# A change to a kernel

A Trainium2 kernel in raw Bass. Each change is traced through the code before it is run; then its result is given, and at the end why.

## The inputs

From the reference program:

~~~python
D_MODEL = 1024
BATCH = 1
SEQ = 512
DEPTH = 1
CHUNK = 64
ROPE_THETA = 10000.0
RMS_EPS = 1e-6
NEG_INF = -1e30
A_HEADS = 8
A_HEAD_DIM = 64
A_WIDTH = A_HEADS * A_HEAD_DIM
IDX_HEADS = 8
IDX_DIM = 64
IDX_ROPE_DIM = 32
TOPK_MAX = 256
SPARSE_Q_BLOCK = 32
B_HEADS = 8
B_NOPE_DIM = 64
B_ROPE_DIM = 32
B_QK_DIM = B_NOPE_DIM + B_ROPE_DIM
B_V_DIM = 64
B_WIDTH = B_HEADS * B_V_DIM
Q_LORA = 384
KV_LORA = 256
DENSE_Q_BLOCK = 128
D_MIX = A_WIDTH + B_WIDTH
IN_SPLITS = (A_WIDTH, A_WIDTH, A_WIDTH, A_WIDTH, IDX_HEADS * IDX_DIM, IDX_DIM, IDX_HEADS,
             Q_LORA, KV_LORA, B_ROPE_DIM, B_WIDTH)
D_IN = 4 * A_WIDTH + IDX_HEADS * IDX_DIM + IDX_DIM + IDX_HEADS + Q_LORA + KV_LORA + B_ROPE_DIM + B_WIDTH
DEPTH_2 = 4
N_MIXERS = 3
BLOCK = 128
N_BUCKETS = 32
MAX_DISTANCE = 128
N_BIAS_CH = 16
DA_HEADS = 8
DA_QK_DIM = 64
DA_V_DIM = 2 * DA_QK_DIM
SB_HEADS = 16
SB_DIM = D_MODEL // SB_HEADS
SW_Q_HEADS = 16
SW_KV_HEADS = 4
SW_DIM = 64
SW_WINDOW = 128
D_FF = 2752
def setup_inputs(seed=0):
    out = dict(first_inputs(seed))
    for name, value in second_inputs(seed + 1).items():
        if name != "x":
            out[name + "_2"] = value
    return out
def setup_inputs(seed=0):
    import zlib
    import numpy as np
    out = dict(_drawn_inputs(seed))
    spreads = {}
    factors = {'norm_gain': 3.956,
     'a_q_norm': 8.0,
     'a_k_norm': 8.0,
     'b_q_latent_norm': 8.0,
     'b_kv_latent_norm': 8.0,
     'b_q_norm': 8.0,
     'b_k_norm': 8.0,
     'sw_sinks_2': 64.0,
     'rel_bias_2': 2.798,
     'attn_norm_2': 8.0,
     'ffn_norm_2': 8.0,
     'da_lambda_2': 8.0,
     'da_subln_2': 8.0,
     'sw_w_qkv_2': 5.435,
     'ffn_conv_b_2': 8.0}
    for name, (base, spread) in spreads.items():
        noise = np.random.default_rng([zlib.crc32(name.encode()), seed]).standard_normal(out[name].shape)
        drawn = base * np.exp(spread * noise) if base else spread * noise
        out[name] = __import__('jax').numpy.asarray(drawn.astype(out[name].dtype))
    for name, factor in factors.items():
        out[name] = (out[name] * factor).astype(out[name].dtype)
    return out
~~~

## The kernel

This version passes the check below. Parts that the changes do not touch are left out, as marked.

~~~python
from contextlib import ExitStack, contextmanager
import math
import numpy as np
import concourse.bass as bass
from concourse import mybir
F32 = mybir.dt.float32
F32R = mybir.dt.float32r
ALU = mybir.AluOpType
ACT = mybir.ActivationFunctionType
AX = mybir.AxisListType
P = 128
S = 512
D = 1024
KT = D // P
TT = S // P
CHUNK = 64
EPS = 1e-6
BIG = 1e30
# ... lines 19 to 26 left out
F_TILES = 22
DOWN_K = (8, 8, 6)
UP_PIECES = F_TILES
# ... lines 30 to 32 left out
BLOCK_OFF = (0, 128, 384, 768)
PACKED = 1280
BAND_OFF = (0, 128, 384, 640)
CAUSAL = [(0, P * (i + 1)) for i in range(TT)]
# ... lines 37 to 41 left out
MIXER = ("diff", "stick", "window", "diff")
C_NORM0 = 0
# ... lines 44 to 59 left out
class Stage:
    def __init__(self, base, totals):
        self.base, self.totals = base, totals
    def at(self, name, k):
        return self.base.get(name, 0) + k
    def slot(self, name, k, n):
        return (self.base.get(name, 0) + k) % n
# ... lines 67 to 79 left out
UNITS_WINDOW = unit_order(16, 1, lambda h: 0, False)
# ... lines 81 to 87 stand in the diff
    def attn(heads, units, outs, **extra):
        t = {"unit_ready": units, "unit_taken": units, "rl_ready": heads, "normed": heads * TT,
             "turned": heads, "at_ready": heads, "pv_done": heads, "oh_ready": outs, "ol_ready": outs}
        t.update(extra)
# ... lines 92 to 102 stand in the diff
            ("latent", linear(3, 5 + 16, ct_hi=5, ssv_ready=2, ssl_ready=2, ssy_ready=2)),
# ... lines 104 to 122 stand in the diff
                 (f"up{l}", linear(UP_PIECES, 2 * UP_PIECES, conv_cols=UP_PIECES, tap2=2 * UP_PIECES,
                                   tap1=2 * UP_PIECES, tap0=2 * UP_PIECES, silu=UP_PIECES, hid=UP_PIECES,
# ... lines 125 to 127 left out
    stages, at = {}, {}
    for name, totals in plan:
# ... lines 130 to 133 left out
class Memory:
    def __init__(self, nc, ctx):
# ... lines 136 to 140 left out
        self.raw = [self.keep(f"raw{i}", [P, 2048]) for i in range(2)]
        self.whi = [self.keep(f"whi{i}", [P, 2048], F32R) for i in range(2)]
# ... lines 143 to 148 stand in the diff
        self.y = self.keep("y", [P, S])
        self.rtok = self.keep("rtok", [P, TT])
# ... lines 151 to 158 left out
        self.sq = self.at("sq", [P, 2, S], sq_at)
# ... lines 160 to 171 left out
        self.gate = self.at("gate", [P, KT, S], o + 32768)
# ... lines 173 to 214 left out
        self.qT = self.at("qT", [P, KT, S], o)
        self.kT = self.at("kT", [P, KT, S], o + 16384)
        self.v = self.at("v", [P, TT, D], o + 32768)
        self.e_s = [self.at(f"e_s{i}", [P, PACKED], o + 49152 + 5120 * i) for i in range(2)]
        self.e = [[self.at(f"e{i}{j}", [P, PACKED], o + 49152 + 10240 * i + 5120 * j) for j in range(2)]
                  for i in range(2)]
# ... lines 221 to 232 stand in the diff
        self.at_w = [self.at(f"at_w{i}", [P, 896], o + 35840 + 3584 * i) for i in range(2)]
        self.wbias = self.at("wbias", [P, N_CH, 256], o + 43008)
        self.ow_l = self.at("ow_l", [P, KT, S], o + 59392, F32R)
        self.oh = self.at("oh", [P, KT, S], o, F32R)
        self.ol = self.at("ol", [P, KT, S], o + 16384, F32R)
# ... lines 238 to 245 left out
        self.ring = [psum(f"ring{i}", 512) for i in range(4)]
# ... lines 247 to 255 left out
    def at(self, name, shape, offset, dt=F32):
        self.place[name] = offset
        return self.nc.alloc_sbuf_tensor_at(name, shape, dt, offset=offset)
    def keep(self, name, shape, dt=F32):
        size = 4 * int(np.prod(shape[1:]))
        t = self.at(name, shape, self.top, dt)
        self.top += -(-size // 32) * 32
        return t
# ... lines 264 to 269 left out
def three_passes(pe, out, w_hi, w_lo, x_hi, x_lo, first, last, weights_stationary=True):
# ... lines 271 to 274 left out
        ins = pe.matmul(out, stationary, moving, start=first and n == 0, stop=last and n == 2)
    return ins
def tensor_program(pe, m, st, plan):
    def wait_piece(b, k):
        pe.wait_ge(m["lo_done"], b.at("piece", k) + 1)
# ... lines 280 to 292 stand in the diff
    def token_piece(b, i, j):
        wait_piece(b, i + j)
        slot = b.slot("piece", j, 2)
        for half in range(2):
            wait_unit_free(b, 2 * i + 2 * j + half)
            out = m.ring[b.slot("unit_ready", 2 * j + half, 4)]
            for t in range(2 * half, 2 * half + 2):
                for k in range(KT):
                    w = slice(k * 256, (k + 1) * 256)
                    tok = slice(t * P, (t + 1) * P)
                    ins = three_passes(pe, out[:, (t % 2) * 256:(t % 2 + 1) * 256], m.whi[slot][:, w],
                                       m.wlo[slot][:, w], m.xh[:, k, tok], m.xl[:, k, tok],
# ... lines 305 to 335 stand in the diff
                token_piece(b, 2 * n, j)
        token_piece(b, 0, 10)
    def index(b):
        n = 0
        def turn(src):
# ... lines 341 to 344 left out
            ins.then_inc(m["unit_ready"], 1)
# ... lines 346 to 349 left out
        for f in range(4):
# ... lines 351 to 353 left out
            for hh in range(2):
                part = slice(64 * hh, 64 * hh + 64)
# ... lines 356 to 420 left out
        half = lambda h: slice(64 * (h % 2), 64 * (h % 2) + 64)
# ... lines 422 to 425 left out
    def latent(b):
# ... lines 427 to 435 left out
        for j in range(3):
            wait_piece(b, j)
            slot = b.slot("piece", j, 2)
# ... lines 439 to 451 left out
    def attn_b(b):
# ... lines 453 to 458 left out
        half = lambda h: slice(64 * (h % 2), 64 * (h % 2) + 64)
        pe.wait_ge(m["qkb_ready"], 1)
        soft_attention(b, 8, UNITS_B, lambda h, j: m.qp[h % 2][0:B_QK, :], lambda h, j: m.kp[h % 2][0:B_QK, :],
                       1, prep, lambda h: m.e_b[h % 2], CAUSAL, CAUSAL_TURN,
# ... lines 463 to 470 stand in the diff
                wait_piece(b, i * len(parts) + j)
                slot = b.slot("piece", j, 2)
                for half in range(2):
                    if c == 0:
                        wait_unit_free(b, 2 * i + 2 * g + half)
                    out = m.ring[b.slot("unit_ready", 2 * g + half, 4)][:]
# ... lines 477 to 482 stand in the diff
                        ins.then_inc(m["unit_ready"], 1)
                if c < len(parts) - 1:
# ... lines 485 to 505 stand in the diff
    def attn_diff(b):
        half = lambda j: slice(64 * j, 64 * j + 64)
# ... lines 508 to 511 left out
        soft_attention(b, 8, UNITS_DIFF, lambda h, j: m.qT[half(j), h, :], lambda h, j: m.kT[half(j), h, :],
                       2, lambda h: [], lambda h: m.e[h % 2][0], CAUSAL, CAUSAL_TURN,
                       causal_pv(b, lambda h: m.aT[h % 2], lambda h, kk: m.v[:, kk, P * h:P * h + P],
                                 lambda h: m.out[:], wait_out), True)
# ... lines 516 to 521 stand in the diff
        pv = causal_pv(b, lambda h: m.aT[h % 2], lambda h, kk: m.v[:, kk, 64 * h:64 * h + 64],
                       lambda h: m.out[half(h), :], wait_out)
# ... lines 524 to 539 stand in the diff
    def attn_window(b):
        half = lambda h: slice(64 * (h % 2), 64 * (h % 2) + 64)
        pe.wait_ge(m["unit_taken"], b.at("unit_taken", 0))
        def pv(h):
            if h % 2 == 0 and h >= 2:
                pe.wait_ge(m["ol_ready"], b.at("ol_ready", h // 2))
# ... lines 546 to 550 left out
            ins.then_inc(m["pv_done"], 1)
# ... lines 552 to 568 stand in the diff
            w_in(b)
# ... lines 570 to 576 left out
            attn_b(b)
# ... lines 578 to 591 stand in the diff
    with pool.Fori(0, n_pieces // 2) as n:
        for slot in range(2):
            pool.wait_ge(m["hi_done"], 2 * n + slot + 1)
            pool.tensor_tensor(m.wlo[slot][:], m.raw[slot][:], m.whi[slot][:].bitcast(F32),
                               ALU.subtract).then_inc(m["lo_done"], 1)
def sync_program(sp, m, d, n_pieces, st, finish):
    for q in range(4):
        sp.dma_start(m.h[:, 2 * q:2 * q + 2, :], d["x"][:, 2 * q:2 * q + 2, :]).then_inc(m[f"x_landed{q}"], 16)
        if q == 0:
            sp.dma_start(m.cols[:], d["cols"]).then_inc(m["cols_landed"], 16)
    for slot in range(2):
# ... lines 603 to 609 left out
    sp.dma_start(m.sinks[:], bass.AP(tensor=rows2.tensor, offset=0, ap=[[0, P], [1, N_CH]])).then_inc(m["consts"], 16)
    sp.dma_start(rearranged(m.lam_in, "p a b c -> p (a b c)"),
                 bass.AP(tensor=rows2.tensor, offset=N_CH, ap=[[0, P], [1, 512]])).then_inc(m["consts"], 16)
# ... lines 613 to 616 left out
        for slot in range(2):
# ... lines 618 to 620 left out
N_CONSTS = 9 * 16
def scalar_program(act, m, d, st, plan, n_pieces):
    def split_hi(b, n, j):
        p = b.at("piece", 0) + j
        if p >= n_pieces:
            return
        act.wait_ge(m[f"raw{p % 2}"], 16 * (p // 2 + 1) + 16 * n)
        act.activation(m.whi[p % 2][:], m.raw[p % 2][:], ACT.Copy).then_inc(m["hi_done"], 1)
    def after_piece(b, n, j):
        act.wait_ge(m["unit_ready"], b.at("unit_ready", 4 * n + 2 * j + 2))
        split_hi(b, n, j + 2)
    def split_x(b, k, gain):
# ... lines 633 to 650 stand in the diff
        act.wait_ge(m["var_ready"], b.at("var_ready", 1))
        act.activation(m.y[:], m.var[:], ACT.Ln).then_inc(m["lnv_ready"], 1)
        act.wait_ge(m["lnv_ready"], b.at("lnv_ready", 1))
        act.activation(m.y[:], m.y[:], ACT.Exp, scale=-0.5).then_inc(m["rs_ready"], 1)
    def gates(b):
        for j in range(4):
            after_piece(b, 0, j)
            for u in (2 * j, 2 * j + 1):
                act.wait_ge(m["unit_taken"], b.at("unit_taken", u + 1))
                act.activation(m.gate[:, u, :], m.gate[:, u, :], ACT.Silu).then_inc(m["gate_ready"], 1)
# ... lines 661 to 665 left out
        act.activation(y, y, ACT.Exp, scale=-0.5).then_inc(m["ssy_ready"], 1)
# ... lines 667 to 694 left out
    def take_turned(b, h, at_of, width):
        act.wait_ge(m["turned"], b.at("turned", h + 1))
        if h >= 2:
            act.wait_ge(m["pv_done"], b.at("pv_done", h - 1))
        act.activation(at_of(h)[:, 0:width], m.turn[:, 0:width], ACT.Copy).then_inc(m["at_ready"], 1)
# ... lines 700 to 709 left out
    def attn_diff(b, layer):
        scale = 1.0 - lambda_init(layer)
# ... lines 712 to 720 left out
        for s in range(8 + 5):
# ... lines 722 to 733 left out
            if 3 <= s < 11:
                h = s - 3
                act.wait_ge(m["unit_taken"], b.at("unit_taken", UNITS_DIFF[("sum", h)] + 1))
                act.activation(m.ov[h % 2][:], m.ov[h % 2][:], ACT.Ln).then_inc(m["oln_ready"], 1)
                act.wait_ge(m["oln_ready"], b.at("oln_ready", h + 1))
                act.activation(m.ov[h % 2][:], m.ov[h % 2][:], ACT.Exp, scale=-0.5).then_inc(m["ors_ready"], 1)
            if 4 <= s < 12:
                h = s - 4
                act.wait_ge(m["on_ready"], b.at("on_ready", h + 1))
# ... lines 743 to 777 stand in the diff
        for q in range(4):
# ... lines 779 to 781 left out
        for s in range(16 + 2):
            if s < 16:
                exps(b, UNITS_WINDOW, s, 1, lambda s, j: m.e_w[s % 2], BAND_W, BAND_OFF)
                act.activation(m.lsink[:, s % 2, :], m.nmax[:, s % 2, 0, :], ACT.Exp,
                               bias=m.sinks[:, s:s + 1]).then_inc(m["sunk"], 1)
            if 1 <= s < 17:
                take_turned(b, s - 1, lambda h: m.at_w[h % 2], 896)
            if s >= 3 and s % 2:
                f = (s - 3) // 2
# ... lines 791 to 796 stand in the diff
                if c < parts - 1:
                    act.wait_ge(m["part_used"], b.at("part_used", g * (parts - 1) + c + 1))
                else:
                    act.wait_ge(m["unit_ready"], b.at("unit_ready", 2 * g + 2))
# ... lines 801 to 806 left out
    def qkv(b, pieces):
        if pieces % 4:
            for j in range(pieces):
                after_piece(b, 0, j)
            return
        with act.Fori(0, pieces // 2) as n:
# ... lines 813 to 818 stand in the diff
                act.wait_ge(m["conv_cols"], b.at("conv_cols", 2 * n + j + 1))
                for g in range(2):
                    k = 4 * n + 2 * j + g
                    act.wait_ge(m["unit_taken"], b.at("unit_taken", k + 1))
                    act.activation(m.taps[j][g][:], m.u[g][:], ACT.Identity, scale=m.conv[j][:, 4 * g + 2:4 * g + 3],
                                   bias=m.conv[j][:, 4 * g + 3:4 * g + 4]).then_inc(m["tap2"], 1)
                act.wait_ge(m["tap0"], b.at("tap0", 4 * n + 2 * j + 1))
                act.activation(m.taps[j][0][:], m.taps[j][0][:], ACT.Silu).then_inc(m["silu"], 1)
# ... lines 827 to 860 left out
CAUSAL_W = [n for _, n in CAUSAL]
BAND_W = [n for _, n in BAND]
def vector_program(dve, m, st, plan):
# ... lines 864 to 874 left out
    def split_lo(b, k, gain):
# ... lines 876 to 894 stand in the diff
        chain(dve.memset(m.band[:], BIG))
        dve.wait_ge(m["diag_ready"], 2)
        dve.tensor_copy(m.band[:, P:2 * P], m.diag[:, 3 * P:S]).then_inc(m["diag_ready"], 1)
        dve.wait_ge(m["lam_exp"], 1)
        for slot, layer in enumerate(l for l in range(N_LAYERS) if MIXER[l] == "diff"):
            ins = dve.scalar_tensor_tensor(m.neg_lam[:, slot:slot + 1], m.lam_sum[:, 2 * slot + 1:2 * slot + 2],
# ... lines 901 to 908 stand in the diff
        dve.wait_ge(m["newton"], b.at("newton", 1))
        dve.tensor_tensor(m.r[:], m.r[:], m.y[:], ALU.mult).then_inc(m["newton"], 1)
# ... lines 911 to 920 stand in the diff
                dve.wait_ge(m["unit_ready"], b.at("unit_ready", 4 * n + j + 1))
# ... lines 922 to 928 stand in the diff
# ... lines 929 to 935 left out
    def group_rsqrt(b, k, groups, width):
        dve.tensor_scalar(m.ssv[:, 0:groups], m.ss[:, 0:groups], 1.0 / width, EPS, ALU.mult, ALU.add).then_inc(m["ssv_ready"], 1)
# ... lines 938 to 943 left out
    def group_norm(b, k, x, groups, width, gain, span=2048):
# ... lines 945 to 947 left out
        for g in range(0, groups, step):
            sq = m.tmp[:, 0:step * width].rearrange("p (g w) -> p g w", w=width)
# ... lines 950 to 1018 left out
            dve.tensor_copy(dst[:], ring(b, n)[:]).then_inc(m["unit_taken"], 1)
# ... lines 1020 to 1143 left out
    def attn_diff(b, layer):
        slot = MIXER[:layer].count("diff")
        scale = 1.0 - lambda_init(layer)
        e = lambda s, j: m.e[s % 2][j]
        for s in range(8 + 6):
# ... lines 1149 to 1188 left out
            if 5 <= s < 13:
                h = s - 5
                dve.wait_ge(m["oh_ready"], b.at("oh_ready", h + 1))
                dve.scalar_tensor_tensor(m.ol[:, h, :], m.ot[h % 4][:], scale, m.oh[:, h, :].bitcast(F32), ALU.mult,
# ... lines 1193 to 1222 stand in the diff
    def attn_window(b):
        e = lambda s, j: m.e_w[s % 2]
        dve.wait_ge(m["wbias_landed"], 64)
        for s in range(18):
# ... lines 1227 to 1229 left out
            if 1 <= s < 17:
# ... lines 1231 to 1233 left out
                dve.tensor_tensor(m.lsum[:, h % 2, 0, :], m.lsum[:, h % 2, 0, :], m.lsink[:, h % 2, :],
                                  ALU.add).then_inc(m["lsum"], 1)
# ... lines 1236 to 1239 left out
    def residual(b, gain):
        for k in range(KT + 1):
            if k < KT:
                wait_unit(b, k)
# ... lines 1244 to 1249 stand in the diff
                wait_unit(b, k)
                dve.scalar_tensor_tensor(m.qT[:, k, :], ring(b, k)[:], -0.125, m.r[:], ALU.mult,
                                         ALU.mult).then_inc(m["unit_taken"], 1)
            for k in range(8, 10):
                wait_unit(b, k)
                for g in range(2):
                    src = slice(64 * g, 64 * g + 64)
                    for to in range(2):
                        ins = dve.tensor_tensor(m.kd[64 * to:64 * to + 64, 2 * (k - 8) + g, :], ring(b, k)[src, :],
                                                m.r[src, :], ALU.mult)
                        if (g, to) != (1, 1):
# ... lines 1261 to 1266 stand in the diff
                                  ring(b, 10 + half)[:].rearrange("p (t c) -> p t c", t=2),
                                  rtok_spread(half, 256), ALU.mult).then_inc(m["unit_taken"], 1)
# ... lines 1269 to 1274 stand in the diff
                dve.wait_ge(m["unit_ready"], b.at("unit_ready", 4 * n + j + 1))
                dve.tensor_tensor(m.v[:, 2 * half:2 * half + 2, bass.ds(512 * n + (256 * (j // 2) - 2048), 256)],
                                  ring(b, j)[:].rearrange("p (t c) -> p t c", t=2),
                                  rtok_spread(half, 256), ALU.mult).then_inc(m["unit_taken"], 1)
    def up(b, layer):
        with dve.Fori(0, UP_PIECES // 2) as n:
            for j in range(2):
                t = 2 * n + j
                g0 = 2 * j
                col = bass.ds(16 * n + (C_CONV + 8 * (F_TILES * layer + j)), 8)
                dve.wait_ge(m["unit_ready"], b.at("unit_ready", 4 * n + g0 + 1))
                dve.tensor_scalar(m.conv[j][:], m.cols[:, col], 1.0, None, ALU.mult).then_inc(m["conv_cols"], 1)
                for g in range(2):
                    dve.wait_ge(m["unit_ready"], b.at("unit_ready", 4 * n + g0 + g + 1))
                    dve.tensor_tensor(m.u[g][:], ring(b, g0 + g)[:], m.r[:], ALU.mult).then_inc(m["unit_taken"], 1)
                dve.wait_ge(m["conv_cols"], b.at("conv_cols", t + 1))
                for g in range(2):
                    y = m.taps[j][g]
                    dve.wait_ge(m["tap2"], b.at("tap2", 4 * n + g0 + g + 1))
                    dve.scalar_tensor_tensor(y[:, 1:S], m.u[g][:, 0:S - 1], m.conv[j][:, 4 * g + 1:4 * g + 2], y[:, 1:S],
                                             ALU.mult, ALU.add).then_inc(m["tap1"], 1)
                for g in range(2):
                    y = m.taps[j][g]
                    dve.wait_ge(m["tap1"], b.at("tap1", 4 * n + g0 + g + 1))
                    dve.scalar_tensor_tensor(y[:, 2:S], m.u[g][:, 0:S - 2], m.conv[j][:, 4 * g:4 * g + 1], y[:, 2:S],
                                             ALU.mult, ALU.add).then_inc(m["tap0"], 1)
                dve.wait_ge(m["tap0"], b.at("tap0", 4 * n + g0 + 2))
                dve.wait_ge(m["silu"], b.at("silu", t + 1))
                y = m.taps[j][1]
                dve.tensor_tensor(y[:], m.taps[j][0][:], y[:], ALU.mult).then_inc(m["hid"], 1)
                dve.wait_ge(m["hid"], b.at("hid", t + 1))
                dst = bass.ds(t, 1)
                hh = m.hh[:, dst, :].rearrange("p a s -> p (a s)")
                dve.tensor_scalar(hh, y[:], 1.0, None, ALU.mult).then_inc(m["hh_ready"], 1)
                dve.wait_ge(m["hh_ready"], b.at("hh_ready", t + 1))
                dve.tensor_tensor(m.hl[:, dst, :].rearrange("p a s -> p (a s)"), y[:], hh.bitcast(F32),
                                  ALU.subtract).then_inc(m["hl_ready"], 1)
# ... lines 1312 to 1316 left out
    for name in plan:
        b = st[name]
        layer = int(name[-1]) if name[-1].isdigit() else None
# ... lines 1320 to 1326 stand in the diff
            w_in(b)
# ... lines 1328 to 1355 left out
def build(nc, d, out, stop=None):
    stages, totals = plan_stages()
    plan = list(stages)
    if stop:
        plan = plan[:plan.index(stop) + 1]
# ... lines 1361 to 1407 left out
        w, np.cumsum([512, 512, 512, 512, 512, 64, 8, Q_LORA, KV_LORA, B_ROPE]), axis=1)
    rest = np.concatenate([c_q[:, 256:], k_i, w_i, k_r, np.zeros((D, 24), w.dtype)], axis=1)
    out = column_pieces(g_a) + column_pieces(g_b)
    for part in (q_a, k_a, q_i, v_a, c_kv, c_q[:, :256], rest):
# ... lines 1412 to 1419 left out
        up, f = x["ffn_w_up_2"][l], x["ffn_w_up_2"].shape[2] // 2
# ... lines 1421 to 1436 left out
def column_vectors(x):
    tiles = lambda v: v.reshape(-1, P).T
    parts = [tiles(x["norm_gain"][0])]
# ... lines 1440 to 1449 left out
    return np.concatenate(parts, axis=1)
def rope_table(dims, theta=10000.0):
    half = dims // 2
# ... lines 1453 to 1455 left out
    return np.concatenate([cos, cos, sin], axis=1).reshape(TT, P, 3 * half).transpose(1, 0, 2).astype(np.float32)
# ... lines 1457 to 1463 left out
def shape_constants():
    i = np.arange(P)
    chunk = np.zeros((P, S), np.float32)
    chunk[:, 3 * P:] = np.where((i[None] // CHUNK) > (i[:, None] // CHUNK), BIG, 0.0)
# ... lines 1468 to 1474 stand in the diff
            "cols": column_vectors(x), "relb": x["rel_bias_2"],
# ... lines 1476 to 1488 left out
~~~

## The check

Each version is built for the chip and then run in the instruction-level simulator with its race detector on. The run must end, and the outputs must be finite and agree with the reference within bounds. A version can fail by a data race, a semaphore race, a deadlock, NaN or inf, wrong values, a read of memory that it has not written, or a refusal by the build. The simulator fills memory that was never written with NaN and refuses most reads of bytes that still belong to an earlier tile.

## Change 1, to the kernel above

~~~diff
--- before.py
+++ after.py
@@ -81,7 +81,7 @@
 def plan_stages():
     def residual(parts, last=False):
         t = {"piece": 4 * parts, "unit_ready": 8, "unit_taken": 8, "part_used": 4 * (parts - 1),
-             "sq_ready": KT, "sq_used": KT}
+             "sq_ready": KT, "sq_added": KT - 1}
         if not last:
             t.update({"xh_ready": KT, "xl_ready": KT})
         return t
@@ -92,11 +92,11 @@
         return t
     def linear(pieces, units, **extra):
         return {"piece": pieces, "unit_ready": units, "unit_taken": units, **extra}
-    norm = {"var_ready": 1, "lnv_ready": 1, "rs_ready": 1, "newton": 2, "r_ready": 1}
+    norm = {"sq_summed": 1, "var_ready": 1, "lnv_ready": 1, "rs_ready": 1, "newton": 2, "r_ready": 1}
     rtok = {"r_turned": 1, "rtok_ready": 1}
-    plan = [("first", {"xh_ready": KT, "xl_ready": KT, "sq_ready": KT, "sq_used": KT}),
-            ("norm_in", {**norm, **rtok}),
-            ("gates", linear(4, 8, gate_ready=8)),
+    plan = [("first", {"xh_ready": KT, "xl_ready": KT, "sq_ready": KT, "sq_added": KT - 1}),
+            ("norm_in", norm),
+            ("gates", linear(4, 8, gate_ready=8, **rtok)),
             ("w_in", linear(11, 22, ssv_ready=4, ssl_ready=4, ssy_ready=4)),
             ("index", {"unit_ready": 5 + 24, "unit_taken": 5 + 24}),
             ("attn_a", attn(8, len(UNITS_A), 4, exped=32, o_taken=4)),
@@ -104,19 +104,19 @@
             ("attn_b", attn(8, len(UNITS_B), 4, exped=32, o_taken=4)),
             ("w_out", residual(1))]
     for l in range(N_LAYERS):
-        plan.append((f"norm_a{l}", {**norm, **rtok}))
+        plan.append((f"norm_a{l}", norm))
         if MIXER[l] == "diff":
-            plan += [(f"qkv{l}", linear(12, 24)),
+            plan += [(f"qkv{l}", linear(12, 24, **rtok)),
                      (f"attn{l}", attn(8, len(UNITS_DIFF), 8, exped=64, c1_ready=8, e1_scaled=32, o_taken=8,
                                        osq_ready=8, oln_ready=8, ors_ready=8, on_ready=8))]
         elif MIXER[l] == "stick":
-            plan += [(f"qkv{l}", linear(12, 24)),
+            plan += [(f"qkv{l}", linear(12, 24, **rtok)),
                      (f"attn{l}", {"unit_ready": 64, "unit_taken": 64, "absed": 64, "expabs": 64,
-                                   "lned": 64, "sp_ready": 64, "sp_masked": 64, "scanned": 64,
-                                   "arg_ready": 64, "exped": 64, "turned": 16, "at_ready": 16,
+                                   "lned": 64, "sp_ready": 64, "scanned": 64,
+                                   "exped": 16, "turned": 16, "at_ready": 16,
                                    "pv_done": 16, "oh_ready": 8, "ol_ready": 8})]
         else:
-            plan += [(f"qkv{l}", linear(6, 12, k_copied=2)),
+            plan += [(f"qkv{l}", linear(6, 12, **rtok)),
                      (f"attn{l}", attn(16, len(UNITS_WINDOW), 8, exped=64, sunk=16, lsum=16))]
         plan += [(f"w_o{l}", residual(1)),
                  (f"norm_f{l}", dict(norm)),
@@ -143,6 +143,7 @@
         self.wlo = [self.keep(f"wlo{i}", [P, 2048], F32R) for i in range(2)]
         self.cols = self.keep("cols", [P, N_COLS])
         self.ident = self.keep("ident", [P, P])
+        self.ident_r = self.keep("ident_r", [P, P], F32R)
         self.ones = self.keep("ones", [P, P])
         self.r = self.keep("r", [P, S])
         self.var = self.keep("var", [P, S])
@@ -221,12 +222,11 @@
         self.aT = [self.at(f"aT{i}", [P, PACKED], o + 69632 + 5120 * i) for i in range(2)]
         self.toep = [self.at(f"toep{i}", [P, 2, S], o + 79872 + 4096 * i) for i in range(2)]
         self.ov = [self.at(f"ov{i}", [P, S], o + 88064 + 2048 * i) for i in range(2)]
-        self.sp = [self.at(f"sp{i}", [P, S], o + 79872 + 2048 * i) for i in range(2)]
-        self.sln = [self.at(f"sln{i}", [P, S], o + 83968 + 2048 * i) for i in range(2)]
-        self.scan = [self.at(f"scan{i}", [P, S], o + 88064 + 2048 * i) for i in range(2)]
+        self.sln = [self.at(f"sln{i}", [P, S], o + 79872 + 2048 * i) for i in range(4)]
+        self.scan = [self.at(f"scan{i}", [P, S], o + 88064 + 2048 * i) for i in range(4)]
         self.unit_row = self.at("unit_row", [P, S], o + 59392)
-        self.strict = self.at("strict", [P, P], o + 61440)
-        self.strict_neg = self.at("strict_neg", [P, P], o + 61952)
+        self.strict_neg = self.at("strict_neg", [P, P], o + 61440)
+        self.strict_add = self.at("strict_add", [P, P], o + 61952, F32R)
         self.kd = self.at("kd", [P, 4, S], o + 16384)
         self.v_w = self.at("v_w", [P, TT, 256], o + 24576)
         self.e_w = [self.at(f"e_w{i}", [P, 896], o + 28672 + 3584 * i) for i in range(2)]
@@ -280,13 +280,17 @@
     def wait_unit_free(b, k):
         if not isinstance(k, int) or b.at("unit_taken", k) >= 4:
             pe.wait_ge(m["unit_taken"], b.at("unit_taken", k) - 3)
-    def feature_piece(b, i, j, xs):
+    def feature_piece(b, i, j, xs, norm_of=None):
         wait_piece(b, i + j)
         slot = b.slot("piece", j, 2)
         for half in range(2):
             wait_unit_free(b, 2 * i + 2 * j + half)
             out = m.ring[b.slot("unit_ready", 2 * j + half, 4)][:]
+            if half == 1 and norm_of:
+                square_sum(norm_of)
             for k in range(KT):
+                if half == 0 and norm_of:
+                    pe.wait_ge(m["xl_ready"], b.at("xl_ready", k + 1 - KT))
                 w = slice(k * 256 + half * P, k * 256 + (half + 1) * P)
                 ins = three_passes(pe, out, m.whi[slot][:, w], m.wlo[slot][:, w], *xs[k], k == 0, k == KT - 1)
             ins.then_inc(m["unit_ready"], 1)
@@ -305,31 +309,25 @@
                                        k == 0, k == KT - 1, weights_stationary=False)
             ins.then_inc(m["unit_ready"], 1)
     X = [(m.xh[:, k, :], m.xl[:, k, :]) for k in range(KT)]
-    def square_sum(b, i, j):
-        pe.wait_ge(m["sq_ready"], b.at("sq_ready", i + j) + 1)
-        if isinstance(i, int) and i + j == 0 and b.at("var_ready", 0) > 0:
-            pe.wait_ge(m["var_ready"], b.at("var_ready", 0))
-        return pe.matmul(m.out[:], m.ones[:], m.sq[:, j % 2, :], start=i + j == 0 if isinstance(i, int) else False,
-                         stop=i + j == KT - 1 if isinstance(i, int) else False, skip_group_check=True)
-    def first(b):
-        pe.wait_ge(m["set_up"], 2)
+    def square_sum(nb):
+        pe.wait_ge(m["sq_added"], nb.at("sq_added", 0))
+        pe.matmul(m.out[:], m.ones[:], m.var[:], start=True, stop=True).then_inc(m["sq_summed"], 1)
+    def bias_diagonals(b):
         for lo, n in ((0, 512), (512, TOEP - 512)):
             ins = pe.matmul(m.turn[0:N_CH, lo:lo + n], m.relb[:], m.onehot[:, lo:lo + n], start=True, stop=True)
         ins.then_inc(m["diag_made"], 1)
-        for k in range(KT):
-            square_sum(b, 0, k).then_inc(m["sq_used"], 1)
-    def norm(b, turned):
-        if turned:
-            pe.wait_ge(m["r_ready"], b.at("r_ready", 1))
-            for t in range(TT):
-                ins = pe.transpose(m.out[:, t * P:(t + 1) * P], m.r[:, t * P:(t + 1) * P], m.ident[:])
-            ins.then_inc(m["r_turned"], 1)
-    def wait_split_x(b):
-        pe.wait_ge(m["xl_ready"], b.at("xl_ready", 0))
+    def turn_r(b):
+        pe.wait_ge(m["r_ready"], b.at("r_ready", 0))
+        for t in range(TT):
+            ins = pe.transpose(m.out[:, t * P:(t + 1) * P], m.r[:, t * P:(t + 1) * P], m.ident[:])
+        ins.then_inc(m["r_turned"], 1)
     def gates(b):
-        wait_split_x(b)
         for j in range(4):
-            feature_piece(b, 0, j, X)
+            if j == 2:
+                pe.wait_ge(m["consts"], N_CONSTS)
+                bias_diagonals(b)
+            feature_piece(b, 0, j, X, st["norm_in"] if j == 0 else None)
+        turn_r(b)
     def w_in(b):
         with pe.Fori(0, 5) as n:
             for j in range(2):
@@ -463,8 +461,8 @@
                        causal_pv(b, lambda h: m.at_b[h % 2], lambda h, kk: m.v_b[:, kk, 64 * h:64 * h + 64],
                                  lambda h: m.out[half(h), :], wait_out), False)
     def residual(b, xs_of, parts):
-        pe.wait_ge(m["ol_ready" if len(parts) == 1 else "hl_ready"],
-                   b.at("ol_ready" if len(parts) == 1 else "hl_ready", 0))
+        split = "ol_ready" if len(parts) == 1 else "hl_ready"
+        tiles = sum(parts)
         def group(i, g):
             for c, nk in enumerate(parts):
                 j = g * len(parts) + c
@@ -477,6 +475,8 @@
                     for k in range(nk):
                         w = slice(k * 256 + half * P, k * 256 + (half + 1) * P)
                         kk = sum(parts[:c]) + k
+                        if g == 0 and half == 0:
+                            pe.wait_ge(m[split], b.at(split, kk + 1 - tiles))
                         ins = three_passes(pe, out, m.whi[slot][:, w], m.wlo[slot][:, w], *xs_of(kk),
                                            kk == 0, kk == sum(parts) - 1)
                     if c == len(parts) - 1:
@@ -485,21 +485,19 @@
                     ins.then_inc(m["part_used"], 1)
         for g in range(4):
             group(0, g)
-            if g >= 1:
-                for k in (2 * g - 2, 2 * g - 1):
-                    square_sum(b, 0, k).then_inc(m["sq_used"], 1)
-        for k in (KT - 2, KT - 1):
-            square_sum(b, 0, k).then_inc(m["sq_used"], 1)
-    def qkv(b, mixer):
-        wait_split_x(b)
+    def qkv(b, mixer, nb):
         if mixer == "window":
             for j in range(5):
-                feature_piece(b, 0, j, X)
+                feature_piece(b, 0, j, X, nb if j == 0 else None)
+            turn_r(b)
             token_piece(b, 0, 5)
             return
-        with pe.Fori(0, 4) as n:
+        for j in range(2):
+            feature_piece(b, 0, j, X, nb if j == 0 else None)
+        with pe.Fori(1, 4) as n:
             for j in range(2):
                 feature_piece(b, 2 * n, j, X)
+        turn_r(b)
         with pe.Fori(4, 6) as n:
             for j in range(2):
                 token_piece(b, 2 * n, j)
@@ -516,6 +514,7 @@
     def attn_stick(b):
         half = lambda h: slice(64 * (h % 2), 64 * (h % 2) + 64)
         pe.wait_ge(m["unit_taken"], b.at("unit_taken", 0))
+        pe.wait_ge(m["set_up"], 4)
         def wait_out(h):
             if h % 2 == 0 and h >= 2:
                 pe.wait_ge(m["ol_ready"], b.at("ol_ready", h // 2))
@@ -524,16 +523,20 @@
         for s in range(18):
             if s < 16:
                 for i in range(TT):
-                    wait_unit_free(b, TT * s + i)
-                    pe.matmul(m.ring[b.slot("unit_ready", TT * s + i, 4)][:, 0:P * (i + 1)],
-                              m.qT[half(s), s // 2, i * P:(i + 1) * P], m.kT[half(s), s // 2, 0:P * (i + 1)],
-                              start=True, stop=True).then_inc(m["unit_ready"], 1)
+                    u = TT * s + i
+                    if u >= 4:
+                        pe.wait_ge(m["unit_taken"], b.at("unit_taken", u - 3))
+                    bank = m.ring[b.slot("unit_ready", u, 4)]
+                    pe.matmul(bank[:, 0:P * (i + 1)], m.qT[half(s), s // 2, i * P:(i + 1) * P],
+                              m.kT[half(s), s // 2, 0:P * (i + 1)], start=True, stop=False)
+                    pe.matmul(bank[:, P * i:P * (i + 1)], m.ident_r[:], m.strict_add[:], start=False,
+                              stop=True).then_inc(m["unit_ready"], 1)
             if s >= 2:
                 pe.wait_ge(m["at_ready"], b.at("at_ready", s - 1))
                 pv(s - 2)
             if 1 <= s < 17:
+                pe.wait_ge(m["exped"], b.at("exped", s))
                 for i in range(TT):
-                    pe.wait_ge(m["exped"], b.at("exped", TT * (s - 1) + i + 1))
                     for src, dst in CAUSAL_TURN[i]:
                         ins = pe.transpose(m.turn[:, dst:dst + P], m.e_s[(s - 1) % 2][:, src:src + P], m.ident[:])
                 ins.then_inc(m["turned"], 1)
@@ -552,17 +555,18 @@
         soft_attention(b, 16, UNITS_WINDOW, lambda h, j: m.qT[half(h), h // 2, :],
                        lambda h, j: m.kd[half(h), h // 4, :], 1, lambda h: [], lambda h: m.e_w[h % 2],
                        BAND, BAND_TURN, pv, False)
-    def up(b):
-        wait_split_x(b)
-        with pe.Fori(0, UP_PIECES // 2) as n:
+    def up(b, nb):
+        for j in range(2):
+            feature_piece(b, 0, j, X, nb if j == 0 else None)
+        with pe.Fori(1, UP_PIECES // 2) as n:
             for j in range(2):
                 feature_piece(b, 2 * n, j, X)
     for name in plan:
         b = st[name]
         if name == "first":
-            first(b)
-        elif name.startswith("norm"):
-            norm(b, "r_turned" in b.totals)
+            pe.wait_ge(m["set_up"], 1)
+        elif name == "norm_last":
+            square_sum(b)
         elif name == "gates":
             gates(b)
         elif name == "w_in":
@@ -578,14 +582,14 @@
         elif name == "w_out":
             residual(b, lambda k: (m.o1h[k][:], m.o1l[k][:]), (KT,))
         elif name.startswith("qkv"):
-            qkv(b, MIXER[int(name[-1])])
+            qkv(b, MIXER[int(name[-1])], st[f"norm_a{name[-1]}"])
         elif name.startswith("attn"):
             {"diff": attn_diff, "stick": attn_stick, "window": attn_window}[MIXER[int(name[-1])]](b)
         elif name.startswith("w_o"):
             ol = m.ow_l if MIXER[int(name[-1])] == "window" else m.ol
             residual(b, lambda k: (m.oh[:, k, :], ol[:, k, :]), (KT,))
         elif name.startswith("up"):
-            up(b)
+            up(b, st[f"norm_f{name[-1]}"])
         elif name.startswith("down"):
             residual(b, lambda k: (m.hh[:, k, :], m.hl[:, k, :]), DOWN_K)
 def pool_program(pool, m, n_pieces):
@@ -633,18 +637,19 @@
         act.activation(m.xh[:, k, :], m.h[:, k, :], ACT.Copy,
                        scale=m.cols[:, gain + k:gain + k + 1]).then_inc(m["xh_ready"], 1)
     def square(b, k):
-        if b.at("sq_used", k - 1) >= 1:
-            act.wait_ge(m["sq_used"], b.at("sq_used", k - 1))
-        act.activation(m.sq[:, k % 2, :], m.h[:, k, :], ACT.Square).then_inc(m["sq_ready"], 1)
+        if k >= 3:
+            act.wait_ge(m["sq_added"], b.at("sq_added", k - 2))
+        dst = m.var[:] if k == 0 else m.sq[:, k % 2, :]
+        act.activation(dst, m.h[:, k, :], ACT.Square).then_inc(m["sq_ready"], 1)
     def first(b):
         act.wait_ge(m["cols_landed"], 16)
         for k in range(KT):
             if k % 2 == 0:
                 act.wait_ge(m[f"x_landed{k // 2}"], 16)
+            split_x(b, k, C_NORM0)
             square(b, k)
-            split_x(b, k, C_NORM0)
-        split_hi(b, 0, 0)
-        split_hi(b, 0, 1)
+            if k in (1, 5):
+                split_hi(b, 0, k // 4)
         act.wait_ge(m["lam_sum"], 1)
         act.activation(m.lam_sum[:], m.lam_sum[:], ACT.Exp).then_inc(m["lam_exp"], 1)
     def norm(b):
@@ -743,35 +748,34 @@
                 act.activation(m.oh[:, h, :], m.ot[h % 4][:], ACT.Copy, scale=scale).then_inc(m["oh_ready"], 1)
     def attn_stick(b):
         act.wait_ge(m["unit_taken"], b.at("unit_taken", 0))
-        act.dma_start(m.strict[:], d["strict"][0]).then_inc(m["strict_landed"], 16)
-        act.dma_start(m.strict_neg[:], d["strict"][1]).then_inc(m["strict_landed"], 16)
-        def weight_exp(u):
-            row = m.e_s[u // TT % 2][:, BLOCK_OFF[u % TT]:BLOCK_OFF[u % TT] + CAUSAL_W[u % TT]]
-            act.wait_ge(m["arg_ready"], b.at("arg_ready", u + 1))
-            act.activation(row, row, ACT.Exp).then_inc(m["exped"], 1)
-        for s in range(18):
-            if s < 16:
-                for i in range(TT):
-                    u, n = TT * s + i, CAUSAL_W[i]
-                    part = m.sln[u % 2][:, 0:n]
-                    act.wait_ge(m["unit_ready"], b.at("unit_ready", u + 1))
-                    if u >= 2:
-                        act.wait_ge(m["sp_ready"], b.at("sp_ready", u - 1))
-                    act.activation(part, m.ring[b.slot("unit_ready", u, 4)][:, 0:n], ACT.Abs).then_inc(m["absed"], 1)
-                    act.wait_ge(m["absed"], b.at("absed", u + 1))
-                    act.activation(part, part, ACT.Exp, scale=-1.0).then_inc(m["expabs"], 1)
-                    act.wait_ge(m["expabs"], b.at("expabs", u + 1))
-                    act.activation(part, part, ACT.Ln, bias=1.0).then_inc(m["lned"], 1)
-                    if u >= 1:
-                        weight_exp(u - 1)
-            if s == 16:
-                weight_exp(63)
-            if 1 <= s < 17:
-                take_turned(b, s - 1, lambda h: m.aT[h % 2], PACKED)
-            if s >= 3 and s % 2:
-                f = (s - 3) // 2
+        act.dma_start(m.strict_neg[:], d["strict"]).then_inc(m["strict_landed"], 16)
+        def part(u):
+            return m.sln[u % 4][:, 0:CAUSAL_W[u % TT]]
+        for u in range(64 + 8):
+            if u < 64:
+                act.wait_ge(m["unit_ready"], b.at("unit_ready", u + 1))
+                if u >= 4:
+                    act.wait_ge(m["scanned"], b.at("scanned", u - 3))
+                act.activation(part(u), m.ring[b.slot("unit_ready", u, 4)][:, 0:CAUSAL_W[u % TT]],
+                               ACT.Abs).then_inc(m["absed"], 1)
+            if 1 <= u < 65:
+                act.wait_ge(m["absed"], b.at("absed", u))
+                act.activation(part(u - 1), part(u - 1), ACT.Exp, scale=-1.0).then_inc(m["expabs"], 1)
+            if 2 <= u < 66:
+                act.wait_ge(m["expabs"], b.at("expabs", u - 1))
+                act.activation(part(u - 2), part(u - 2), ACT.Ln, bias=1.0).then_inc(m["lned"], 1)
+            if u % TT == 2 and 6 <= u < 70:
+                h = (u - 6) // TT
+                act.wait_ge(m["unit_taken"], b.at("unit_taken", TT * h + TT))
+                act.activation(m.e_s[h % 2][:], m.e_s[h % 2][:], ACT.Exp).then_inc(m["exped"], 1)
+            if u % TT == 3 and 7 <= u < 71:
+                take_turned(b, (u - 7) // TT, lambda h: m.aT[h % 2], PACKED)
+            if u >= 15 and u % 8 == 7:
+                f = (u - 15) // 8
                 act.wait_ge(m["pv_done"], b.at("pv_done", 2 * f + 2))
                 act.activation(m.oh[:, f, :], m.out[:], ACT.Copy).then_inc(m["oh_ready"], 1)
+        act.wait_ge(m["pv_done"], b.at("pv_done", 16))
+        act.activation(m.oh[:, 7, :], m.out[:], ACT.Copy).then_inc(m["oh_ready"], 1)
     def attn_window(b):
         act.wait_ge(m["bias_stored"], 32)
         act.wait_ge(m["unit_taken"], b.at("unit_taken", 0))
@@ -791,6 +795,8 @@
                 act.wait_ge(m["pv_done"], b.at("pv_done", 2 * f + 2))
                 act.activation(m.oh[:, f, :], m.out[:], ACT.Copy).then_inc(m["oh_ready"], 1)
     def residual(b, parts, gain):
+        if parts > 1:
+            act.preload_act_table_set("natural_log_exp_and_others")
         for g in range(4):
             for c in range(parts):
                 j = g * parts + c
@@ -813,6 +819,7 @@
             for j in range(2):
                 after_piece(b, n, j)
     def up(b):
+        act.preload_act_table_set("silu_and_others")
         with act.Fori(0, UP_PIECES // 2) as n:
             for j in range(2):
                 after_piece(b, n, j)
@@ -876,19 +883,29 @@
         dve.wait_ge(m["xh_ready"], b.at("xh_ready", k + 1))
         dve.scalar_tensor_tensor(m.xl[:, k, :], m.h[:, k, :], m.cols[:, gain + k:gain + k + 1],
                                  m.xh[:, k, :].bitcast(F32), ALU.mult, ALU.subtract).then_inc(m["xl_ready"], 1)
+    def add_square(b, k):
+        dve.wait_ge(m["sq_ready"], b.at("sq_ready", k + 1))
+        if k == 0:
+            return
+        if k >= 2:
+            dve.wait_ge(m["sq_added"], b.at("sq_added", k - 1))
+        dve.tensor_tensor(m.var[:], m.var[:], m.sq[:, k % 2, :], ALU.add).then_inc(m["sq_added"], 1)
     def ring(b, k):
         return m.ring[b.slot("unit_ready", k, 4)]
     def wait_unit(b, k):
         dve.wait_ge(m["unit_ready"], b.at("unit_ready", k + 1))
     def first(b):
+        dve.memset(m.ones[:], 1.0).then_inc(m["set_up"], 1)
+        for k in range(KT):
+            split_lo(b, k, C_NORM0)
+            add_square(b, k)
         dve.wait_ge(m["consts"], N_CONSTS)
-        dve.memset(m.ones[:], 1.0).then_inc(m["set_up"], 1)
         dve.tensor_scalar(m.neg_sinks[:], m.sinks[:], -1.0, None, ALU.mult).then_inc(m["set_up"], 1)
+        dve.tensor_copy(m.ident_r[:], m.ident[:]).then_inc(m["set_up"], 1)
         chain(dve.tensor_tensor(m.lam_prod[:], m.lam_in[:, :, 0:4:2, :], m.lam_in[:, :, 1:4:2, :], ALU.mult))
         dve.tensor_reduce(m.lam_sum[:], rearranged(m.lam_prod, "p a b c -> p (a b) c"), AX.X,
                           ALU.add).then_inc(m["lam_sum"], 1)
-        for k in range(KT):
-            split_lo(b, k, C_NORM0)
+    def bias_diagonals():
         dve.wait_ge(m["diag_made"], 1)
         dve.tensor_scalar(m.diag[:, 0:S], m.turn[0:N_CH, 0:S], -1.0, None, ALU.mult).then_inc(m["diag_ready"], 1)
         dve.memset(m.diag[:, S:TOEP], BIG).then_inc(m["diag_ready"], 1)
@@ -901,8 +918,8 @@
                                            -lambda_init(layer), m.lam_sum[:, 2 * slot:2 * slot + 1],
                                            ALU.add, ALU.subtract)
         ins.then_inc(m["diag_ready"], 1)
-    def norm(b, turned):
-        dve.wait_ge(m["sq_used"], b.at("sq_used", 0))
+    def norm(b):
+        dve.wait_ge(m["sq_summed"], b.at("sq_summed", 1))
         dve.tensor_scalar(m.var[:], m.out[:], 1.0 / D, EPS, ALU.mult, ALU.add).then_inc(m["var_ready"], 1)
         dve.wait_ge(m["rs_ready"], b.at("rs_ready", 1))
         dve.scalar_tensor_tensor(m.r[:], m.y[:], -0.5, m.var[:], ALU.mult, ALU.mult).then_inc(m["newton"], 1)
@@ -911,10 +928,10 @@
         dve.wait_ge(m["newton"], b.at("newton", 2))
         dve.scalar_tensor_tensor(m.r[:], m.r[:], 1.5, m.y[:], ALU.add, ALU.mult).then_inc(m["r_ready"], 1)
         dve.wait_ge(m["r_ready"], b.at("r_ready", 1))
-        if turned:
-            dve.wait_ge(m["r_turned"], b.at("r_turned", 1))
-            dve.tensor_copy(m.rtok[:], m.out[:, 0:S:P]).then_inc(m["rtok_ready"], 1)
-            dve.wait_ge(m["rtok_ready"], b.at("rtok_ready", 1))
+    def take_rtok(b):
+        dve.wait_ge(m["r_turned"], b.at("r_turned", 1))
+        dve.tensor_copy(m.rtok[:], m.out[:, 0:S:P]).then_inc(m["rtok_ready"], 1)
+        dve.wait_ge(m["rtok_ready"], b.at("rtok_ready", 1))
     def feature_loop(b, n0, n1, dst, tile0, factor):
         with dve.Fori(n0, n1) as n:
             for j in range(4):
@@ -922,7 +939,10 @@
                 dve.scalar_tensor_tensor(dst[:, bass.ds(4 * n + (j - tile0), 1), :].rearrange("p a s -> p (a s)"),
                                          ring(b, j)[:], factor, m.r[:], ALU.mult, ALU.mult).then_inc(m["unit_taken"], 1)
     def gates(b):
-        feature_loop(b, 0, 2, m.gate, 0, 1.0)
+        feature_loop(b, 0, 1, m.gate, 0, 1.0)
+        bias_diagonals()
+        feature_loop(b, 1, 2, m.gate, 0, 1.0)
+        take_rtok(b)
     def rtok_spread(half, width):
         return m.rtok[:, 2 * half:2 * half + 2].unsqueeze(2).broadcast_to([P, 2, width])
     def rope(x_all, x1, x2, cos2, sin, t0, t1a, t1b, t0a, t0b):
@@ -1193,30 +1213,33 @@
                                          ALU.subtract).then_inc(m["ol_ready"], 1)
     def attn_stick(b):
         own.done(dve.memset(m.unit_row[:], 1.0))
+        dve.wait_ge(m["strict_landed"], 16)
         own.settle()
-        dve.wait_ge(m["strict_landed"], 32)
-        for s in range(18):
-            for i in range(TT if s < 16 else 0):
-                u, n = TT * s + i, CAUSAL_W[i]
-                z = ring(b, u)[:, 0:n]
-                sp, scan = m.sp[u % 2], m.scan[u % 2]
-                row = m.e_s[s % 2][:, BLOCK_OFF[i]:BLOCK_OFF[i] + n]
-                dve.wait_ge(m["lned"], b.at("lned", u + 1))
-                dve.scalar_tensor_tensor(sp[:, 0:n], z, 0.0, m.sln[u % 2][:, 0:n], ALU.max,
-                                         ALU.add).then_inc(m["sp_ready"], 1)
-                dve.wait_ge(m["sp_ready"], b.at("sp_ready", u + 1))
-                dve.tensor_tensor(sp[:, n - P:n], sp[:, n - P:n], m.strict[:], ALU.mult).then_inc(m["sp_masked"], 1)
-                dve.wait_ge(m["sp_masked"], b.at("sp_masked", u + 1))
-                dve.tensor_tensor_scan(scan[:, 0:n][:, ::-1], m.unit_row[:, 0:n], sp[:, 0:n][:, ::-1], 0.0,
-                                       ALU.mult, ALU.add).then_inc(m["scanned"], 1)
-                dve.wait_ge(m["scanned"], b.at("scanned", u + 1))
+        dve.tensor_copy(m.strict_add[:], m.strict_neg[:]).then_inc(m["set_up"], 1)
+        for u in range(64 + 3):
+            if 2 <= u < 66:
+                v = u - 2
+                n, s, i = CAUSAL_W[v % TT], v // TT, v % TT
+                dve.wait_ge(m["scanned"], b.at("scanned", v + 1))
                 if s >= 2 and i == 0:
                     dve.wait_ge(m["turned"], b.at("turned", s - 1))
-                dve.tensor_tensor(row, z, scan[:, 0:n], ALU.subtract).then_inc(m["unit_taken"], 1)
-                dve.wait_ge(m["unit_taken"], b.at("unit_taken", u + 1))
-                dve.tensor_tensor(row[:, n - P:n], row[:, n - P:n], m.strict_neg[:], ALU.add).then_inc(m["arg_ready"], 1)
-            if s >= 3 and s % 2:
-                take_low(b, (s - 3) // 2, m.ol)
+                dve.tensor_tensor(m.e_s[s % 2][:, BLOCK_OFF[i]:BLOCK_OFF[i] + n], ring(b, v)[:, 0:n],
+                                  m.scan[v % 4][:, 0:n], ALU.subtract).then_inc(m["unit_taken"], 1)
+            if 1 <= u < 65:
+                n, v = CAUSAL_W[(u - 1) % TT], u - 1
+                dve.wait_ge(m["sp_ready"], b.at("sp_ready", v + 1))
+                if v >= 4:
+                    dve.wait_ge(m["unit_taken"], b.at("unit_taken", v - 3))
+                dve.tensor_tensor_scan(m.scan[v % 4][:, 0:n][:, ::-1], m.unit_row[:, 0:n],
+                                       m.sln[v % 4][:, 0:n][:, ::-1], 0.0, ALU.mult, ALU.add).then_inc(m["scanned"], 1)
+            if u < 64:
+                n = CAUSAL_W[u % TT]
+                sp = m.sln[u % 4][:, 0:n]
+                dve.wait_ge(m["lned"], b.at("lned", u + 1))
+                dve.scalar_tensor_tensor(sp, ring(b, u)[:, 0:n], 0.0, sp, ALU.max, ALU.add).then_inc(m["sp_ready"], 1)
+            if u >= 16 and u % 8 == 0:
+                take_low(b, (u - 16) // 8, m.ol)
+        take_low(b, 7, m.ol)
     def take_low(b, f, ol):
         dve.wait_ge(m["oh_ready"], b.at("oh_ready", f + 1))
         dve.tensor_tensor(ol[:, f, :], m.out[:], m.oh[:, f, :].bitcast(F32), ALU.subtract).then_inc(m["ol_ready"], 1)
@@ -1244,6 +1267,8 @@
                 dve.tensor_tensor(m.h[:, k, :], ring(b, k)[:], m.h[:, k, :], ALU.add).then_inc(m["unit_taken"], 1)
             if k >= 1 and gain is not None:
                 split_lo(b, k - 1, gain)
+            if k >= 1:
+                add_square(b, k - 1)
     def qkv(b, mixer):
         if mixer == "window":
             for k in range(8):
@@ -1261,6 +1286,7 @@
                             own.done(ins)
                 own.settle()
                 ins.then_inc(m["unit_taken"], 1)
+            take_rtok(b)
             for half in range(2):
                 wait_unit(b, 10 + half)
                 dve.tensor_tensor(m.v_w[:, 2 * half:2 * half + 2, :],
@@ -1269,6 +1295,7 @@
             return
         feature_loop(b, 0, 2, m.qT, 0, -0.125 if mixer == "diff" else 0.125)
         feature_loop(b, 2, 4, m.kT, 8, 1.0)
+        take_rtok(b)
         with dve.Fori(4, 6) as n:
             for j in range(4):
                 half = j % 2
@@ -1320,7 +1347,7 @@
         if name == "first":
             first(b)
         elif name.startswith("norm"):
-            norm(b, "r_turned" in b.totals)
+            norm(b)
         elif name == "gates":
             gates(b)
         elif name == "w_in":
@@ -1468,7 +1495,7 @@
     before = (i[None] < i[:, None]).astype(np.float32)
     return {"ident": np.eye(P, dtype=np.float32), "onehot": bucket_one_hot(), "trig_a": rope_table(A_DIM),
             "trig_b": rope_table(B_ROPE), "chunk": chunk,
-            "strict": np.stack([before, (before - 1) * np.float32(BIG)])}
+            "strict": (before - 1) * np.float32(BIG)}
 def host_arrays(x):
     row = lambda *names: np.concatenate([np.ravel(x[n]) for n in names])[None]
     return {"x": x["x"][0].T.reshape(KT, P, S).transpose(1, 0, 2), "pieces": weight_pieces(x),
~~~

### Trace

1. The hunks in order.
- Plan: `sq_used` (8) becomes `sq_added` (7), `sq_summed` is added, and `rtok` moves to gates/qkv. Stick drops `sp_masked` and `arg_ready`, and its `exped` becomes 16. Its `oh_ready` stays 8.
- Memory: `ident_r` (512 bytes) is kept. `sln` and `scan` become four slots each at o+79872 and o+88064. `strict` goes and `strict_add` comes.
- PE: one square sum into `m.out`, per-k `xl_ready` and `ol_ready`/`hl_ready` waits, later bias diagonals and `turn_r`. In stick a mask matmul is added, with `exped` once per head.
- ACT: square 0 goes into `m.var`. Attn_stick becomes a skewed loop of 72 steps with a trailing `oh` copy. Table preloads are added.
- DVE: `add_square`, reordered first and gates, `take_rtok`, and a skewed stick loop of 67 steps.
- Host: `strict` becomes one array.

2. Square chain: can a `sq` slot be overwritten before it is added? `square(b, 3)` waits `sq_added` 1, and add 1 has read sq[1]. `square(b, 7)` waits 5, and add 5 read sq[1]. Adds give 7 increments for k=1..7, as planned. Square 0 fills `m.var`, and add 1 waits `sq_ready` 2. `square_sum(nb)` waits `nb.at("sq_added", 0)`, the total before the norm, so all seven adds are in. It closes.

3. First and gates: are `ones`, `ident`, `relb` present? `ones` is covered by `wait_ge(m["set_up"], 1)`, and the memset is DVE's first increment. `bias_diagonals` and `turn_r` on PE come after `wait_ge(m["consts"], N_CONSTS)`. `ident_r` is copied on DVE after its own consts wait. DVE frees units 0..3, then waits `diag_made`, which PE issues before piece 2, so no cycle. `split_hi` at k=1 and k=5 gives j 0 and 1.

4. `m.out` shared by the sum and the turned r: the sum increments `sq_summed`, DVE reads it into `var` and ends with `r_ready`, and `turn_r` waits `r_ready` before its transposes. `take_rtok` waits `r_turned`. In qkv, PE issues four units before the loop while DVE still works on r. The ring has four banks, so no wait on a later event arises. Closed.

5. Stick mask: the first matmul starts columns 0..P(i+1) of the bank; the second adds `ident_r` times `strict_add` on the last 128 with `start=False`. The Trainium skill on PSUM says a matmul without first_mm adds where the bit is set, and the first matmul set those bits. Masked entries become about -1e30: Abs 1e30, Exp 0, Ln(1) 0, max(z,0) 0, so softplus 0 and weight Exp 0. No inf. `strict_add` is written after `strict_landed` 16, and its increment makes `set_up` 4, which PE awaits.

6. Stick slots: Abs u waits `scanned` u-3, so scan u-4 has read sln[u%4]. Scan v waits `unit_taken` v-3, so scan[v%4] has been read. `e_s[s%2]` is rewritten after `turned` s-1, which covers head s-2. These close.

7. Does the skew deadlock? Take h=4. ACT step 18 runs Abs 18, Exp 17, Ln 16, then waits `unit_taken` 16 for head 3. DVE step 16 does its sp on lned 17, which Ln 16 gave; its `take_low` 0 needs `oh_ready` 1 from ACT step 15. DVE step 17 then takes v=15, giving count 16. Abs 18 needs unit 18, which needs `unit_taken` 15, given by DVE's take of v=14 at step 16. ACT step 19 waits `turned` 4; PE step 4 first needs `ol_ready` 1 from DVE step 16. No cycle.

8. Count the `oh` copies on ACT. `for u in range(64 + 8)` runs u=0..71. The condition `if u >= 15 and u % 8 == 7` holds for u=15, 23, 31, 39, 47, 55, 63, 71, so `f = (u - 15) // 8` is 0, 1, ..., 7. At u=71 it waits `pv_done` 16 and writes `m.oh[:, 7, :]`, bringing `oh_ready` to 8. After the loop stand `act.wait_ge(m["pv_done"], b.at("pv_done", 16))` and another `act.activation(m.oh[:, 7, :], m.out[:], ACT.Copy).then_inc(m["oh_ready"], 1)`. That makes nine increments against the planned 8, and tile 7 is written twice.

9. Is the DVE loop the same? `range(64 + 3)` ends at u=66; u=16..64 by eights gives f=0..6, and the trailing `take_low(b, 7, m.ol)` is the only f=7. So only ACT doubles it.

10. Can anything order the second copy against DVE's read? `take_low(b, 7)` waits `oh_ready` 8, met by the copy at u=71. It then reads `m.out` and `m.oh[:, 7, :]`. The second ACT copy waits only `pv_done` 16, already met, and writes the same `oh` tile. No semaphore runs from DVE's read to that write, nor from that write to the read. Both also read `m.out`, one PSUM bank; the Trainium skill on PSUM counts ScalarE-read against VectorE-read in one bank × quadrant as a collision.

11. Further on, the residual of that layer waits `ol_ready`, and PE then reads `oh[:, 7, :]`, again unordered against the second write. The window stage's `oh_ready` thresholds are built on a base of 8 per stick stage, so each is met one increment early: DVE's low half may read an `oh` tile being written.

12. In the simulator the bytes rewritten equal the first ones, so there step 10 changes no value by itself, but the detector judges order. Space: `scan` now ends at o+96256, and o's base and the other ends are left out, so no total can be formed. The table preloads touch no data. No earlier stage showed an open access.

13. Weighing: the doubled copy of tile 7 lies on every schedule, and its write of `oh` and read of the `m.out` bank are unordered with DVE's last `take_low`. The shifted `oh_ready` counts come later and fail in the same manner. The forecast is a data race in the stick layer's final tile.

Verdict before the run: it fails with a data race (chance of passing: 4 in 100).

### Result

The version failed with a data race.

~~~text
RaceCondition: Single-core race (core 0)
WRITE(oh_179) without proper synchronization with prior op WRITE(oh_179) which is Activation instruction #680, but this WRITE is only synchronized with Activation instructions through #679.
Prior Instruction I-1620 : ACT Activation wait:S[pv_done]>=40 out=[dt.float32r@oh_179_set+3584:[[4096, 128], [1, 512]]] in=[dt.float32@out_set:[[512, 128], [1, 512]], 0, 1, 0] func=ActivationFunctionType.Copy  update:S[oh_ready]++1
Current Instruction I-1622 : ACT Activation wait:S[pv_done]>=40 out=[dt.float32r@oh_179_set+3584:[[4096, 128], [1, 512]]] in=[dt.float32@out_set:[[512, 128], [1, 512]], 0, 1, 0] func=ActivationFunctionType.Copy  update:S[oh_ready]++1
~~~

## Trying a fix

Step 8 found this fault. Instructions I-1620 and I-1622 are the copy at u=71 and the trailing copy of `m.oh[:, 7, :]`: both wait `pv_done` 40 and write `oh_179_set+3584`, element 7 x 512. The repair must leave one copy; the loop already gives it.

~~~diff
--- before.py
+++ after.py
@@ -775,6 +775,4 @@
                 act.wait_ge(m["pv_done"], b.at("pv_done", 2 * f + 2))
                 act.activation(m.oh[:, f, :], m.out[:], ACT.Copy).then_inc(m["oh_ready"], 1)
-        act.wait_ge(m["pv_done"], b.at("pv_done", 16))
-        act.activation(m.oh[:, 7, :], m.out[:], ACT.Copy).then_inc(m["oh_ready"], 1)
     def attn_window(b):
         act.wait_ge(m["bias_stored"], 32)
~~~

The loop alone gives `oh_ready` eight increments, f=0 to 7, so each tile is written once and `take_low(b, 7, m.ol)` reads after the only copy. The planned base for the window stage is met exactly, and no other wait depended on the ninth increment. The remaining risk is a fault the early stop hid in the window, last diff or `norm_last` stages; their printed counts and waits close, so a pass is likely. Chance of passing: 88 in 100.

The patched version passed the check.

The run confirms that the loop's eight copies suffice and that the later stages pass in the simulator; the patched version was not run on a chip. It cures the fault for the check by removing the redundant write, adds no order, and gives up none of what the change set out to do. DVE's printed stick loop needs no like repair, since it stops at f = 6. The change's other hunks were tested together, none alone.

## Why change 1 failed

Two ScalarE writes to the same bytes need an order that the check can see, and by the message the issue order of that engine is not one: the second copy would need a wait that covers the first, such as one for the increment that the first makes on completion, or for one that another engine makes after waiting for it, or an explicit drain. Before the change `for s in range(18)` issued copies only at odd s from 3 to 17, eight in all, with none after the loop, so each tile had one write in the stage.

On a chip. This kernel was not run on a chip.

The trace in hindsight. Step 8 decided it, by counting the eight trips and the extra copy after the loop. The reported pair is the two ACT writes themselves; step 10 instead paired the second copy with DVE's `take_low`, and step 13 forecast that pair. The run stopped at the second ACT copy, so it reports nothing about that pair; the missing order that step 10 describes does stand in the code. Step 11's early `oh_ready` thresholds follow from nine increments against 8, and the patched version has neither.

Step 12 left the space total open because o is not printed. The patched version, with the same buffers, passed, which answers that doubt and those of steps 2 to 7 as far as the simulator goes.

To carry over, for the check. When a loop is re-skewed and a trailing copy is added after it, list the trips on which its condition holds, and compare the increments with the planned total; check a doubled write against its own first write too.
